# A change to a kernel

A Trainium2 kernel in Tile for eight cores. Each change is traced through the code before it is run; then its result is given, and at the end why.

## The inputs

From the reference program:

~~~python
D_MODEL = 1024
BATCH = 1
SEQ = 1024
DEPTH = 1
MEM_LEN = 256
SB_HEADS = 8
SB_HEAD_DIM = D_MODEL // 16
SB_WIDTH = SB_HEADS * SB_HEAD_DIM
SB_BLOCK = 128
RET_HEADS = 4
RET_QK_DIM = D_MODEL // 8
RET_V_DIM = 2 * RET_QK_DIM
RET_QK_WIDTH = RET_HEADS * RET_QK_DIM
RET_V_WIDTH = RET_HEADS * RET_V_DIM
RET_CHUNK = 128
ROPE_BASE = 10000.0
N_BRANCHES = 2
OFF_SB_Q = 0
OFF_SB_K = OFF_SB_Q + SB_WIDTH
OFF_SB_V = OFF_SB_K + SB_WIDTH
OFF_RET_Q = OFF_SB_V + SB_WIDTH
OFF_RET_K = OFF_RET_Q + RET_QK_WIDTH
OFF_RET_V = OFF_RET_K + RET_QK_WIDTH
OFF_RET_G = OFF_RET_V + RET_V_WIDTH
OFF_GATE = OFF_RET_G + RET_V_WIDTH
IN_WIDTH = OFF_GATE + N_BRANCHES * D_MODEL
MEM_HEADS = 4
MEM_HEAD_DIM = D_MODEL // MEM_HEADS
FFN_HIDDEN = -(-8 * D_MODEL // (3 * 256)) * 256
DN_ALPHA = (2.0 * DEPTH) ** 0.25
DN_BETA = (8.0 * DEPTH) ** -0.25
LN_EPS = 1e-5
kernel_name = "hybrid_stickbreak_retention_deepnorm"
_drawn_inputs = setup_float32
def setup_float32(seed: int = 0) -> dict:
    key = jax.random.key(0)
    ks = jax.random.split(key, 24)
    nrm = lambda k, shape: jax.random.normal(k, shape, jnp.float32)
    def dense(k, fan_in, fan_out, scale=1.0):
        return nrm(k, (DEPTH, fan_in, fan_out)) * (fan_in ** -0.5) * scale
    gain = lambda k: 1.0 + 0.02 * nrm(k, (DEPTH, D_MODEL))
    bias = lambda k, n: 0.02 * nrm(k, (DEPTH, n))
    col_scale = jnp.concatenate([
        jnp.ones((OFF_SB_V,), jnp.float32),
        jnp.full((SB_WIDTH,), DN_BETA, jnp.float32),
        jnp.ones((2 * RET_QK_WIDTH,), jnp.float32),
        jnp.full((RET_V_WIDTH,), DN_BETA, jnp.float32),
        jnp.ones((RET_V_WIDTH + N_BRANCHES * D_MODEL,), jnp.float32)])
    mem_kv_scale = jnp.concatenate([jnp.ones((D_MODEL,), jnp.float32),
                                    jnp.full((D_MODEL,), DN_BETA, jnp.float32)])
    return {
        "x": nrm(ks[0], (BATCH, SEQ, D_MODEL)),
        "mem": nrm(ks[1], (BATCH, MEM_LEN, D_MODEL)),
        "w_in": dense(ks[2], D_MODEL, IN_WIDTH) * col_scale,
        "b_gate": bias(ks[3], N_BRANCHES * D_MODEL),
        "w_sb_o": dense(ks[4], SB_WIDTH, D_MODEL),
        "w_ret_o": dense(ks[5], RET_V_WIDTH, D_MODEL),
        "w_mix_o": dense(ks[6], D_MODEL, D_MODEL, DN_BETA),
        "ln1_g": gain(ks[7]),
        "ln1_b": bias(ks[8], D_MODEL),
        "w_mem_q": dense(ks[9], D_MODEL, D_MODEL),
        "w_mem_kv": dense(ks[10], D_MODEL, 2 * D_MODEL) * mem_kv_scale,
        "w_mem_o": dense(ks[11], D_MODEL, D_MODEL, DN_BETA),
        "ln2_g": gain(ks[12]),
        "ln2_b": bias(ks[13], D_MODEL),
        "w_ffn_in": dense(ks[14], D_MODEL, 2 * FFN_HIDDEN, DN_BETA),
        "w_ffn_out": dense(ks[15], FFN_HIDDEN, D_MODEL, DN_BETA),
        "ln3_g": gain(ks[16]),
        "ln3_b": bias(ks[17], D_MODEL),
    }
def setup_float32(seed=0):
    import zlib
    import numpy as np
    out = dict(_drawn_inputs(seed))
    spreads = {}
    factors = {'b_gate': 38.346,
     'ln1_g': 7.769,
     'ln1_b': 8.092,
     'ln2_g': 7.929,
     'ln2_b': 7.542,
     'ln3_g': 8.162,
     'ln3_b': 8.212}
    for name, (base, spread) in spreads.items():
        noise = np.random.default_rng([zlib.crc32(name.encode()), seed]).standard_normal(out[name].shape)
        drawn = base * np.exp(spread * noise) if base else spread * noise
        out[name] = __import__('jax').numpy.asarray(drawn.astype(out[name].dtype))
    for name, factor in factors.items():
        out[name] = (out[name] * factor).astype(out[name].dtype)
    return out
def setup_inputs():
    return {k: jnp.asarray(v).astype(jnp.bfloat16) for k, v in setup_float32(0).items()}
~~~

## The kernel

This version passes the check below. Parts that the changes do not touch are left out, as marked.

~~~python
import math
import ml_dtypes
import numpy as np
import concourse.bass as bass
from concourse import mybir
from concourse.libnrt import PhysicalAddress, get_dma_mask_from_physical, logical_to_physical_core_id
BF = mybir.dt.bfloat16
F32 = mybir.dt.float32
ACT = mybir.ActivationFunctionType
ALU = mybir.AluOpType
AX = mybir.AxisListType
ALPHA = 2.0 ** 0.25
EPS = 1e-5
GROUPS = [list(range(8))]
def input_shard_spec():
    return {}
def _chip(arm):
    base = arm.logical - arm.logical % 8
    return arm.logical % 8, [logical_to_physical_core_id(base + r, arm.node_id_4, trn_type="TRN2") for r in range(8)]
def _engines(src, dsts, per):
    free, got = 0xFFFF, {}
    for d in sorted(dsts, key=lambda d: bin(get_dma_mask_from_physical(src, d)).count("1")):
        ok = [e for e in range(16) if (free & get_dma_mask_from_physical(src, d)) >> e & 1][:per]
        assert len(ok) == per
        got[d] = sum(1 << e for e in ok)
        free &= ~got[d]
    return got
def _send_all(tc, cc, sem, pieces_of):
    for arm in tc.SwitchCoreId([mybir.EngineType.Pool]):
        rank, phys = _chip(arm)
        masks = _engines(phys[rank], phys, 2)
        transfers = []
        for r in range(8):
            pa = PhysicalAddress.from_phys(phys[r])
            transfers.append(bass.RemoteDMATransfer(
                dma_engine_mask=masks[phys[r]],
                pieces=[([a], [bass.Dst(b, rid=pa.rid, pnc=pa.pnc, write_sem=sem.sem)]) for a, b in pieces_of(rank, r)],
            ))
        cc.remote_dma_fused(transfers)
def _send_pair(tc, cc, sem, pieces):
    for arm in tc.SwitchCoreId([mybir.EngineType.Pool]):
        rank, phys = _chip(arm)
        peer = phys[rank ^ 1]
        pa = PhysicalAddress.from_phys(peer)
        cc.remote_dma_fused([bass.RemoteDMATransfer(
            dma_engine_mask=_engines(phys[rank], [peer], 8)[peer],
            pieces=[([a], [bass.Dst(b, rid=pa.rid, pnc=pa.pnc, write_sem=sem.sem)]) for a, b in pieces])])
    cc.wait_inc(sem, 8, acquire=[b for _, b in pieces])
def _consts():
    bf = ml_dtypes.bfloat16
    i = np.arange(128)
    ident = np.eye(128, dtype=np.float32)
    maskneg = np.where(i[None, :] >= i[:, None], -1e30, 0.0)
    mask01 = (i[None, :] >= i[:, None]).astype(np.float32)
    ones = np.ones((128, 128), np.float32)
    hi = np.float32(bf(ALPHA))
    lo = np.float32(bf(ALPHA - float(hi)))
    misc = np.concatenate([ident, maskneg, ones / 1024, ones / 256, ident * hi, ident * lo], 1).astype(bf)
    half = 64
    inv = (1.0 / (np.float32(10000.0) ** (np.arange(half, dtype=np.float32) / np.float32(half)))).astype(np.float32)
    ang = (np.arange(1024, dtype=np.float32)[:, None] * inv[None, :]).astype(np.float32)
    cos = np.cos(ang).T
    sin = np.sin(ang).T
    rope = np.concatenate([np.concatenate([cos, cos], 0), np.concatenate([sin, -sin], 0)], 1).astype(bf)
    lg = np.log1p(-np.exp2(-5.0 - np.arange(4, dtype=np.float64)))
    pos = np.arange(1024, dtype=np.float64)
    ksc = np.exp(lg[:, None] * (512.0 - pos)[None, :]) * (128.0 ** -0.5)
    ksc = ksc.reshape(4, 8, 128).transpose(0, 2, 1).astype(np.float32)
    isc = np.exp(lg[:, None] * (pos - 512.0)[None, :]).astype(bf)
    dec = np.where(mask01 > 0, np.exp(lg[:, None, None] * (i[None, None, :] - i[None, :, None])), 0.0) * (128.0 ** -0.5)
    return misc, rope, ksc, isc, dec.astype(np.float32)
def kernel(tc, ins, outs):
# ... lines 73 to 80 left out
    PE, AC = mybir.EngineType.PE, mybir.EngineType.Activation
# ... lines 82 to 85 left out
    w_in_k = kt(w_in)
    pid = nc.sync.partition_id()
    head2 = pid // 2
    half = pid % 2
    tl = tc.sbuf_pool(name="tl", bufs=1)
    ra = tc.sbuf_pool(name="ringA", bufs=10)
    pp = tc.psum_pool(name="ps", bufs=1)
    with tl as tl, ra as ringA, pp as psp, tc.manual_schedule(engines={PE, AC}):
        def ps(shape, dt=F32, tag="g", bufs=4):
            return psp.tile(shape, dt, name="ps", tag=tag, bufs=bufs)
        def slot(ring):
            return ring.tile([128, 8, 512], BF, name="wr", tag="wr")
        def load_cols(ring, w_k, c0, n=512):
            t = slot(ring)
            nc.sync.dma_start(out=t[:, :, 0:n], in_=w_k[:, :, c0:c0 + n])
            return t
        def load_after(ins_, load):
            tc.add_manual_dep(load.ins, ins_.ins.name, mybir.DependencyInfo(mybir.DependencyClass.Sync, mybir.DependencyReason.DATA), reason="an exchange first")
        def copy(e, out, in_):
            return nc.scalar.copy(out, in_) if e == "A" else nc.vector.tensor_copy(out, in_)
        def transpose_rows(dst, src, e):
            p = ps([128, 8, 128], BF, "t", 2)
            for k in range(8):
                nc.tensor.transpose(p[:, k, :], src[:, k * 128:(k + 1) * 128], ident)
            return copy(e, dst, p[:])
        def lin1(w, src, mn=4):
            p = ps([128, 4, 128])
            for m in range(mn):
                for k in range(8):
                    nc.tensor.matmul(p[:, m, :], w[:, k, m * 128:(m + 1) * 128], src[:, k, :], start=k == 0, stop=k == 7)
            return p
        def linT(dst_fn, wch, src, kn=8):
            for hf in range(len(wch)):
                p = ps([128, 4, 128])
                for m in range(4):
                    for k in range(kn):
                        nc.tensor.matmul(p[:, m, :], wch[hf][:, k, m * 128:(m + 1) * 128], src[:, k, :], start=k == 0, stop=k == kn - 1)
                dst_fn(hf, p)
        nc.scalar.preload_act_table_set("sigmoid_and_others")
        sbT = tl.tile([128, 4, 128], BF, name="sbT")
        rtT = tl.tile([128, 8, 128], BF, name="rtT")
        kv = tl.tile([128, 8, 512], BF, name="kv")
        gate = tl.tile([128, 16, 128], BF, name="gate")
        sg = tl.tile([128, 8, 128], BF, name="sg")
        xoT = tl.tile([128, 8, 128], BF, name="xoT")
        vT = tl.tile([128, 48], F32, name="vT")
        nbg = tl.tile([128, 16], F32, name="nbg")
        epsc = tl.tile([128, 1], F32, name="epsc")
        nc.gpsimd.memset(epsc[:], EPS)
        ln3 = tl.tile([128, 2, 1024], BF, name="ln3")
        misc = tl.tile([128, 6, 128], BF, name="misc")
        ident, maskneg, mean1024, mean256, aI, aIlo = (misc[:, i, :] for i in range(6))
        with tc.sbuf_pool(name="p1", bufs=1) as p1:
            nc.sync.dma_start(out=misc[:], in_=misc_d[:, :].rearrange("p (a b) -> p a b", b=128))
            send_sb = p1.tile([64, 8, 128], BF, name="send_sb")
            send_rt = p1.tile([128, 8, 128], BF, name="send_rt")
            send_kv = p1.tile([128, 512], BF, name="send_kv")
            xT = p1.tile([128, 8, 1024], BF, name="xT")
            wsbqk = p1.tile([128, 8, 2, 64], BF, name="wsbqk")
            wvv = p1.tile([128, 8, 192], BF, name="wvv")
            wrqk = p1.tile([128, 8, 2, 128], BF, name="wrqk")
            xr = []
            for r in range(8):
                t = p1.tile([128, 1024], BF, name="xr", bufs=4)
                nc.sync.dma_start(out=t[:], in_=x[r * 128:(r + 1) * 128, :])
                xr.append(t)
                transpose_rows(xT[:, :, r * 128:(r + 1) * 128], t, "AV"[r % 2]) if r < 4 else None
                if r == 3:
                    for t in range(2):
                        nc.sync.dma_start(out=wsbqk[:, :, t, :], in_=w_in_k[:, :, bass.ds(pid * 64 + t * 512, 64)])
                    nc.sync.dma_start(out=wvv[:, :, 0:64], in_=w_in_k[:, :, bass.ds(pid * 64 + 1024, 64)])
                    nc.sync.dma_start(out=wvv[:, :, 64:192], in_=w_in_k[:, :, bass.ds(pid * 128 + 2560, 128)])
            for t in range(2):
                nc.sync.dma_start(out=wrqk[:, :, t, :], in_=w_in_k[:, :, bass.ds(head2 * 128 + 1536 + t * 512, 128)])
            rope = p1.tile([128, 2, 1024], BF, name="rope")
            nc.sync.dma_start(out=rope[:], in_=rope_d[:, :].rearrange("p (a b) -> p a b", a=2))
            ksc = p1.tile([128, 8], F32, name="ksc")
            nc.sync.dma_start(out=ksc[:], in_=ksc_d[bass.ds(head2, 1), :, :].rearrange("o p c -> (o p) c"))
            isc = p1.tile([128, 1024], BF, name="isc")
            nc.sync.dma_start(out=isc[:], in_=isc_d[bass.ds(head2, 1), :].broadcast_to([128, 1024]))
            dec = p1.tile([128, 128], F32, name="dec")
            nc.sync.dma_start(out=dec[:], in_=dec_d[bass.ds(head2, 1), :, :].rearrange("o p c -> (o p) c"))
            vecs = tl.tile([48, 128], BF, name="vecs")
# ... lines 169 to 171 left out
            for r in range(2):
                mr = p1.tile([128, 1024], BF, name="xr", bufs=4)
# ... lines 174 to 179 left out
            for t in range(2):
                nc.sync.dma_start(out=wmkv[:, :, t, :], in_=w_mkv_k[:, :, bass.ds(pid * 128 + t * 1024, 128)])
            xo = p1.tile([128, 1024], BF, name="xr", bufs=4)
            nc.sync.dma_start(out=xo[:], in_=x[bass.ds(pid * 128, 128), :])
            wg = [load_cols(ringA, w_in_k, 3584 + i * 512) for i in range(2)]
            wgates = [load_cols(ringA, w_in_k, 4608 + i * 512) for i in range(4)]
            qT = p1.tile([128, 1024], BF, name="qT")
            kT = p1.tile([128, 1024], BF, name="kT")
            nc.gpsimd.memset(qT[64:128, :], 0.0)
            nc.gpsimd.memset(kT[64:128, :], 0.0)
            vsb = p1.tile([128, 8, 64], BF, name="vsb")
            vrt = p1.tile([128, 8, 128], BF, name="vrt")
            def XT(r):
                transpose_rows(xT[:, :, r * 128:(r + 1) * 128], xr[r], "AV"[r % 2])
            def QK(c):
                p = ps([128, 512])
                for k in range(8):
                    nc.tensor.matmul(p[:], wsbqk[:, k, :, :], xT[:, k, c * 512:(c + 1) * 512], start=k == 0, stop=k == 7)
                nc.vector.tensor_scalar(qT[0:64, c * 512:(c + 1) * 512], p[0:64, :], 0.125, None, ALU.mult)
                nc.scalar.copy(kT[0:64, c * 512:(c + 1) * 512], p[64:128, :])
            def VV(r):
                p = ps([128, 2, 256])
                for j in range(2):
                    for k in range(8):
                        nc.tensor.matmul(p[:, j, 0:192], xT[:, k, (r + j) * 128:(r + j + 1) * 128], wvv[:, k, :], start=k == 0, stop=k == 7)
                nc.vector.tensor_copy(vsb[:, r:r + 2, :], p[:, :, 0:64])
                nc.scalar.copy(vrt[:, r:r + 2, :], p[:, :, 64:192])
            W, WT = {}, {}
            def Z(i):
                K = (i + 1) * 128
                beta = p1.tile([128, 1024], BF, name="beta", bufs=3)
                rem = p1.tile([128, 1024], F32, name="rem", bufs=3)
                for c in range(0, K, 512):
                    n = min(512, K - c)
                    last = c + n == K
                    p = ps([128, 512], F32, "z", 2)
                    nc.tensor.matmul(p[:, 0:n], qT[:, i * 128:(i + 1) * 128], kT[:, c:c + n], start=True, stop=not last)
                    if last:
                        nc.tensor.matmul(p[:, n - 128:n], ident, maskneg, start=False, stop=True)
                    nc.scalar.activation(rem[:, c:c + n], p[:, 0:n], ACT.Sigmoid, scale=-1.0)
                    nc.scalar.activation(beta[:, c:c + n], p[:, 0:n], ACT.Sigmoid)
                R = p1.tile([128, 1024], BF, name="R", bufs=3)
                nc.gpsimd.memset(R[:, K - 1:K], 1.0)
                nc.vector.tensor_tensor_scan(R[:, K - 2::-1], rem[:, K - 1:0:-1], rem[:, K - 1:0:-1], 1.0, ALU.mult, ALU.min)
                if i < 4 or i > 5:
                    nc.gpsimd.tensor_tensor(beta[:, 0:K], beta[:, 0:K], R[:, 0:K], ALU.mult)
                else:
                    nc.vector.tensor_tensor(beta[:, 0:K], beta[:, 0:K], R[:, 0:K], ALU.mult)
                W[i] = beta
            def T(i, e):
                p = ps([128, 8, 128], BF, "t", 2)
                for j in range(i + 1):
                    nc.tensor.transpose(p[:, j, :], W[i][:, j * 128:(j + 1) * 128], ident)
                wT = p1.tile([128, 8, 128], BF, name="wT", bufs=2)
                WT[i] = wT
                return copy(e, wT[:, 0:i + 1, :], p[:, 0:i + 1, :])
            def PV(i):
                po = ps([64, 128])
                for j in range(i + 1):
                    nc.tensor.matmul(po[:], vsb[:, j, :], WT[i][:, j, :], start=j == 0, stop=j == i)
                nc.vector.tensor_copy(send_sb[:, i, :], po[:])
            rq = p1.tile([128, 1024], BF, name="rq")
            rk = p1.tile([128, 1024], BF, name="rk")
            rqs = p1.tile([128, 1024], BF, name="rqs")
            def RP(t, c):
                dst = (rq, rk)[t]
                sl = slice(c * 512, (c + 1) * 512)
                p = ps([128, 512])
                for k in range(8):
                    nc.tensor.matmul(p[:], wrqk[:, k, t, :], xT[:, k, sl], start=k == 0, stop=k == 7)
                raw = p1.tile([128, 512], BF, name="rraw", bufs=2)
                nc.scalar.copy(raw[:], p[:])
                ta = p1.tile([128, 512], BF, name="ra", bufs=2)
                tb = p1.tile([128, 512], BF, name="rb", bufs=2)
                nc.vector.tensor_tensor(tb[0:64, :], raw[64:128, :], rope[64:128, 1, sl], ALU.mult)
                nc.vector.tensor_tensor(tb[64:128, :], raw[0:64, :], rope[0:64, 1, sl], ALU.mult)
                nc.gpsimd.tensor_tensor(ta[:], raw[:], rope[:, 0, sl], ALU.mult)
                nc.vector.tensor_tensor(dst[:, sl], ta[:], tb[:], ALU.add)
                if t == 0:
                    nc.gpsimd.tensor_tensor(rqs[:, sl], rq[:, sl], isc[:, sl], ALU.mult)
            krow = p1.tile([128, 8, 128], BF, name="krow")
            st = p1.tile([128, 8, 128], BF, name="st")
            state = p1.tile([128, 7, 128], BF, name="state")
            def KR():
                p = ps([128, 8, 128], BF, "t", 2)
                for j in range(7):
                    nc.tensor.transpose(p[:, j, :], rk[:, j * 128:(j + 1) * 128], ident)
                nc.vector.tensor_tensor(krow[:, 0:7, :], p[:, 0:7, :], ksc[:, 0:7].unsqueeze(2).broadcast_to([128, 7, 128]), ALU.mult)
            def SD(h):
                p = ps([128, 4, 128])
                for a in range(4):
                    n = h * 4 + a
                    nc.tensor.matmul(p[:, a, :], rk[:, n * 128:(n + 1) * 128], rq[:, n * 128:(n + 1) * 128], start=True, stop=True)
                nc.vector.tensor_tensor(st[:, h * 4:h * 4 + 4, :], p[:], dec[:].unsqueeze(1).broadcast_to([128, 4, 128]), ALU.mult)
            def SN():
                for h in range(2):
                    ns = range(4) if h == 0 else range(4, 7)
                    p = ps([128, 4, 128])
                    for n in ns:
                        for j in range(n + 1):
                            nc.tensor.matmul(p[:, n % 4, :], krow[:, j, :], vrt[:, j, :], start=j == 0, stop=j == n)
                    nc.scalar.copy(state[:, ns[0]:ns[-1] + 1, :], p[:, 0:len(ns), :])
            def RO(h):
                p = ps([128, 4, 128])
                for a in range(4):
                    n = h * 4 + a
                    nc.tensor.matmul(p[:, a, :], vrt[:, n, :], st[:, n, :], start=True, stop=n == 0)
                    if n:
                        nc.tensor.matmul(p[:, a, :], state[:, n - 1, :], rqs[:, n * 128:(n + 1) * 128], start=False, stop=True)
                copy("AV"[h], send_rt[:, h * 4:h * 4 + 4, :], p[:])
            def MT():
                return [transpose_rows(memT[:, :, r * 128:(r + 1) * 128], memr[r], "AV"[r]) for r in range(2)][1]
            def MK():
                p = ps([128, 512])
                for k in range(8):
                    nc.tensor.matmul(p[:, 0:256], wmkv[:, k, 0, :], memT[:, k, :], start=k == 0, stop=k == 7)
                for m in range(2):
                    for k in range(8):
                        nc.tensor.matmul(p[:, 256 + m * 128:384 + m * 128], memT[:, k, m * 128:(m + 1) * 128], wmkv[:, k, 1, :], start=k == 0, stop=k == 7)
                nc.vector.tensor_copy(send_kv[:], p[:])
            def xo_vecs():
                transpose_rows(xoT[:], xo, "A")
                pv = ps([128, 64], BF, "t", 2)
                nc.tensor.transpose(pv[:, 0:48], vecs[:], ident[0:48, 0:48])
                nc.vector.tensor_copy(vT[:], pv[:, 0:48])
                nc.vector.tensor_scalar(nbg[:], pv[:, 0:16], -1.0, None, ALU.mult)
            def G(hf, by_exp=False):
                p = lin1(wgates[hf], xoT)
                gs = gate[:, hf * 4:hf * 4 + 4, :]
                if not by_exp:
                    for m in range(4):
                        last = nc.scalar.activation(gate[:, hf * 4 + m, :], p[:, m, :], ACT.Sigmoid, bias=vT[:, hf * 4 + m:hf * 4 + m + 1])
                    return last
                e = tl.tile([128, 4, 128], F32, name="sgt")
                for m in range(4):
                    nc.scalar.activation(e[:, m, :], p[:, m, :], ACT.Exp, bias=nbg[:, hf * 4 + m:hf * 4 + m + 1], scale=-1.0)
                nc.scalar.activation(e[:], e[:], ACT.Ln, bias=1.0)
                nc.scalar.activation(gs, e[:], ACT.Exp, scale=-1.0)
            def SG(hf):
                p = lin1(wg[hf], xoT)
                t = tl.tile([128, 4, 128], F32, name="sgt")
                nc.scalar.activation(t[:], p[:], ACT.Sigmoid)
                nc.vector.tensor_tensor(sg[:, hf * 4:(hf + 1) * 4, :], p[:], t[:], ALU.mult)
            QK(0); VV(0); XT(4); Z(0); VV(2); XT(5); Z(1); XT(6); Z(2); XT(7); Z(3); T(0, "V"); QK(1); T(1, "A"); PV(0); VV(4); VV(6)
            Z(7); T(2, "V"); PV(1); RP(1, 0); T(3, "A"); PV(2); Z(6); PV(3); RP(1, 1); Z(5); MT(); T(7, "A"); RP(0, 0); PV(7); Z(4); MK()
            ca = tc.collective(replica_groups=GROUPS, shared_outs=[kv[:], sbT[:], rtT[:]], sems=2)
            cc = ca.__enter__()
            _send_all(tc, cc, cc.sems[0], lambda rank, r: [(send_kv[:], kv[:, rank, :])])
            cc.wait_inc(cc.sems[0], 16, acquire=[kv[:]])
            xo_vecs(); after_kv = T(6, "A"); RP(0, 1); PV(6); SG(0); KR(); T(5, "A"); SN(); SD(0); PV(5); SD(1); SG(1); T(4, "A"); RO(0); PV(4); RO(1)
            after_send = G(0)
            G(1)
            nc.scalar.preload_act_table_set("natural_log_exp_and_others")
            _send_all(tc, cc, cc.sems[1], lambda rank, r: [
                (send_rt[:, r, :], rtT[:, rank, :]),
                (send_sb[:, r, :], sbT[(rank % 2) * 64:(rank % 2) * 64 + 64, rank // 2, :])])
            cc.wait_inc(cc.sems[1], 16, acquire=[sbT[:], rtT[:]])
            ca.__exit__(None, None, None)
        with tc.sbuf_pool(name="tl2", bufs=1, reuse_waits="tile") as tl2, tc.sbuf_pool(name="ringB", bufs=7, reuse_waits="tile") as ringB:
            def a2(name):
                return tl2.tile([128, 8, 128], BF, name=name, tag="a2", bufs=6)
            def f2(name, shape):
                return tl2.tile(shape, F32, name=name, tag="f2" + str(math.prod(shape) // 65536), bufs=3)
            hT = tl2.tile([128, 2, 11, 128], BF, name="hT")
            wsbo_t = slot(ringA)
            wsbo = wsbo_t[:].rearrange("p (k h) c -> p k (h c)", h=2)
            load_after(after_kv, nc.sync.dma_start(out=wsbo, in_=kt(ins["w_sb_o"][0])))
            wro = [load_cols(ringA, kt(ins["w_ret_o"][0]), i * 512) for i in range(2)]
            wmix0 = slot(ringA)
            load_after(after_send, nc.sync.dma_start(out=wmix0[:], in_=kt(ins["w_mix_o"][0])[:, :, 0:512]))
            wmix = [wmix0, load_cols(ringA, kt(ins["w_mix_o"][0]), 512)]
            wmq = [load_cols(ringB, kt(ins["w_mem_q"][0]), i * 512) for i in range(2)]
            wmo = [load_cols(ringB, kt(ins["w_mem_o"][0]), i * 512) for i in range(2)]
# ... lines 353 to 364 left out
            for g in range(3):
                n = 4 if g < 2 else 3
                t = slot(order[6 + g])
                tv = t[:].rearrange("p (a h) c -> p a (h c)", h=2)
                nc.sync.dma_start(out=tv[:, 0:n, :], in_=ins["w_ffn_out"][0][bass.ds(half * 1408 + g * 512, n * 128), :].rearrange("(k p) c -> p k c", p=128))
                wfo.append(tv)
            def rstd_of(dst, var):
                nc.scalar.activation(dst, var, ACT.Ln, bias=epsc[:])
                nc.scalar.activation(dst, dst, ACT.Exp, scale=-0.5)
            rt2 = a2("rt2")
            nc.vector.tensor_tensor(rt2[:], rtT[:], rtT[:], ALU.mult)
            pm = ps([128, 4, 128], F32, "z", 2)
            pq = ps([128, 4, 128], F32, "z", 2)
            for src, p in ((rtT, pm), (rt2, pq)):
                for h in range(4):
                    for e in range(2):
                        nc.tensor.matmul(p[:, h, :], mean256, src[:, 2 * h + e, :], start=e == 0, stop=e == 1)
            msq = f2("msq", [128, 4, 128])
            nc.scalar.activation(msq[:], pm[:], ACT.Square)
            tn = tl2.tile([128, 4, 2, 128], F32, name="tn", tag="f4", bufs=2)
            bc2 = lambda a, n=4: a.unsqueeze(2).broadcast_to([128, n, 2, 128])
            r4 = rtT[:].rearrange("p (h e) c -> p h e c", e=2)
            nc.vector.tensor_tensor(tn[:], r4, bc2(pm[:]), ALU.subtract)
            var = f2("var", [128, 4, 128])
            nc.vector.tensor_tensor(var[:], pq[:], msq[:], ALU.subtract)
            rs = f2("rs", [128, 4, 128])
            rstd_of(rs[:], var[:])
            yr = a2("yr")
            tnf = tn[:].rearrange("p h e c -> p (h e) c")
            nc.vector.tensor_tensor(tnf, tnf, sg[:], ALU.mult)
            for hf in range(2):
                nc.vector.tensor_tensor(yr[:, 4 * hf:4 * hf + 4, :].rearrange("p (h e) c -> p h e c", e=2), tn[:, 2 * hf:2 * hf + 2], bc2(rs[:, 2 * hf:2 * hf + 2, :], 2), ALU.mult)
            G(2, True)
            G(3, True)
            mi = a2("mi")
            y_sb = tl2.tile([128, 8, 128], F32, name="ysb", tag="f4", bufs=2)
            linT(lambda hf, p: nc.vector.tensor_tensor(y_sb[:, hf * 4:(hf + 1) * 4, :], p[:], gate[:, hf * 4:(hf + 1) * 4, :], ALU.mult), [wsbo[:, :, 0:512], wsbo[:, :, 512:1024]], sbT, kn=4)
            def ret_out(hf, p):
                t = f2("rot", [128, 4, 128])
                for q in range(2):
                    s = slice(q * 2, q * 2 + 2)
                    ss = slice(hf * 4 + q * 2, hf * 4 + q * 2 + 2)
                    nc.vector.tensor_tensor(t[:, s, :], p[:, s, :], gate[:, 8 + ss.start:8 + ss.stop, :], ALU.mult)
                    nc.vector.tensor_tensor(mi[:, ss, :], y_sb[:, ss, :], t[:, s, :], ALU.add)
            linT(ret_out, wro, yr)
            def warm(n):
                p = ps([128, 512])
                for _ in range(n):
                    nc.tensor.matmul(p[:], ident, misc[:, 0:4, :], start=True, stop=True)
            def residual(src):
                p = [ps([128, 512], F32, "z", 2) for _ in range(2)]
                for k in range(8):
                    o = slice((k % 4) * 128, (k % 4 + 1) * 128)
                    nc.tensor.matmul(p[k // 4][:, o], src[:, k, :], aI, start=k % 4 == 0, stop=False, skip_group_check=True)
                    nc.tensor.matmul(p[k // 4][:, o], src[:, k, :], aIlo, start=False, stop=False, skip_group_check=True)
                return p
            def rows_mm(p, wch, src, ks, cs=(0, 1), last=False):
                for k in ks:
                    for c in cs:
                        nc.tensor.matmul(p[c][:], src[:, k, :], wch[c][:, k, :], start=False, stop=last and k == ks[-1], skip_group_check=True)
            def ln_stats(p, st6):
                mv = tl2.tile([128, 2], F32, name="mv")
                nc.vector.bn_aggr(mv[:], st6[:])
                rs = tl2.tile([128, 1], F32, name="rs3")
                rstd_of(rs[:], mv[:, 1:2])
                return mv, rs
            def rows_ln(dst, p, wch, src, gi, bi):
                st6 = tl2.tile([128, 2, nc.vector.BN_STATS_DIM], F32, name="st6")
                for c in range(2):
                    rows_mm(p, wch, src, (6, 7), (c,), True)
                    nc.vector.bn_stats(st6[:, c, :], p[c][:])
                warm(4)
                mv, rs = ln_stats(p, st6)
                nmr = tl2.tile([128, 1], F32, name="nmr")
                nc.vector.scalar_tensor_tensor(nmr[:], mv[:, 0:1], -1.0, rs[:], ALU.mult, ALU.mult)
                yb = a2("yb")[:].rearrange("p a b -> p (a b)")
                nc.vector.tensor_scalar(yb[:, 0:512], p[0][:], mv[:, 0:1], rs[:, 0:1], ALU.subtract, ALU.mult)
                nc.scalar.activation(yb[:, 512:1024], p[1][:], ACT.Identity, scale=rs[:, 0:1], bias=nmr[:, 0:1])
                for c in range(2):
                    t = ps([128, 4, 128], BF, "t", 2)
                    for m in range(4):
                        nc.tensor.transpose(t[:, m, :], yb[:, (c * 4 + m) * 128:(c * 4 + m + 1) * 128], ident)
                    for m in range(4):
                        k = c * 4 + m
                        g, b = vT[:, gi + k:gi + k + 1], vT[:, bi + k:bi + k + 1]
                        if c:
                            nc.scalar.activation(dst[:, k, :], t[:, m, :], ACT.Identity, scale=g, bias=b)
                        else:
                            nc.vector.tensor_scalar(dst[:, k, :], t[:, m, :], g, b, ALU.mult, ALU.add)
            KORD = (0, 4, 1, 5, 2, 6, 3, 7)
            def cols_mm(banks, per, w_of, src, after):
                M = len(banks) * per
                for k in KORD[:4]:
                    for m in range(M):
                        nc.tensor.matmul(banks[m // per][:, m % per, :], w_of(m, k), src[:, k, :], start=k == 0 and m % per == 0, stop=False, skip_group_check=True)
                for m in range(M):
                    for k in KORD[4:]:
                        nc.tensor.matmul(banks[m // per][:, m % per, :], w_of(m, k), src[:, k, :], start=False, stop=k == 7, skip_group_check=True)
                    after(m)
            x1T = a2("x1T")
            px = residual(xoT)
            rows_mm(px, wmix, mi, range(6))
            rows_ln(x1T, px, wmix, mi, 16, 24)
            mq = a2("mq")
            P = a2("P")[:].rearrange("p (a b) c -> p a (b c)", b=2)
            pT = a2("pT")[:].rearrange("p (a b) c -> p a b c", b=2)
            oT = a2("oT")
            mx = tl2.tile([128, 4], F32, name="mx")
            nmx = tl2.tile([128, 4], F32, name="nmx")
            sm = tl2.tile([128, 4], F32, name="sm")
            rc = tl2.tile([128, 4], F32, name="rc")
            def scores(h):
                p = ps([128, 256])
                for d in range(2):
                    nc.tensor.matmul(p[:], mq[:, 2 * h + d, :], kv[:, 2 * h + d, 0:256], start=d == 0, stop=d == 1)
                hs = slice(h, h + 1)
                nc.vector.reduce_max(mx[:, hs], p[:], AX.X)
                nc.vector.tensor_scalar(nmx[:, hs], mx[:, hs], -0.0625, None, ALU.mult)
                pe = f2("pe", [128, 256])
                nc.scalar.activation(pe[:], p[:], ACT.Exp, bias=nmx[:, hs], scale=0.0625, accum_out=sm[:, hs])
                nc.vector.reciprocal(rc[:, hs], sm[:, hs])
                nc.vector.tensor_scalar(P[:, h, :], pe[:], rc[:, hs], None, ALU.mult)
            def probs_t(h):
                p = ps([128, 2, 128], BF, "t", 2)
                for m in range(2):
                    nc.tensor.transpose(p[:, m, :], P[:, h, m * 128:(m + 1) * 128], ident)
                copy("AV"[h % 2], pT[:, h, :, :], p[:])
            def mem_o(h):
                p = ps([128, 2, 128])
                for e in range(2):
                    for m in range(2):
                        nc.tensor.matmul(p[:, e, :], kv[:, 2 * h + e, 256 + m * 128:384 + m * 128], pT[:, h, m, :], start=m == 0, stop=m == 1)
                copy("VA"[h % 2], oT[:, 2 * h:2 * h + 2, :], p[:])
            mqp = [ps([128, 2, 128]) for _ in range(4)]
            def mq_out(m):
                if m % 2:
                    copy("AV"[m // 2 % 2], mq[:, m - 1:m + 1, :], mqp[m // 2][:])
                if m in (3, 5):
                    scores((m - 3) // 2)
# ... lines 504 to 521 left out
            ev = [slot(ringB) for _ in range(2)]
            cx = tc.collective(replica_groups=GROUPS, shared_outs=[xpT[:], got, ev[0][:], ev[1][:]], sems=4)
            cc = cx.__enter__()
            _send_pair(tc, cc, cc.sems[0], [(x2T[:], xpT[:])])
            def ffn_act(o, g, p, n=2):
                t = tl2.tile([128, 2, 128], F32, name="fsi", bufs=2)
                nc.scalar.activation(t[:, 0:n, :], p[:, 0:n, :], ACT.Silu)
                nc.vector.tensor_tensor(hT[:, o, 2 * g:2 * g + n, :], t[:, 0:n, :], p[:, n:2 * n, :], ALU.mult)
            nc.scalar.preload_act_table_set("silu_and_others")
            for o, src in ((0, x2T), (1, xpT)):
                pf = [ps([128, 4, 128]) for _ in range(2)]
                cols_mm(pf, 4, lambda m, k: wfi[m // 4][:, k, (m % 4) * 128:(m % 4 + 1) * 128], src, lambda m: ffn_act(o, m // 4, pf[m // 4]) if m % 4 == 3 else None)
                for g in range(2, 6):
                    ffn_act(o, g, lin1(wfi[g], src, 4 if g < 5 else 2), 2 if g < 5 else 1)
            nc.scalar.preload_act_table_set("natural_log_exp_and_others")
            py = residual(x2T)
            pp_ = [ps([128, 512]) for _ in range(2)]
            part = a2("part")[:].rearrange("p a b -> p (a b)")
            def ffn_out(o, p, c, ks, first, last):
                for k in ks:
                    nc.tensor.matmul(p[c][:], hT[:, o, k, :], wfo[k // 4][:, k % 4, c * 512:(c + 1) * 512], start=first and k == 0, stop=last and k == ks[-1], skip_group_check=True)
# ... lines 543 to 546 left out
            st6 = tl2.tile([128, 2, nc.vector.BN_STATS_DIM], F32, name="st6")
# ... lines 548 to 554 left out
            yz = tl2.tile([128, 1024], F32, name="yz", tag="f4", bufs=2)
# ... lines 556 to 561 left out
            for arm in tc.SwitchCoreId([mybir.EngineType.Pool]):
                rank, phys = _chip(arm)
                if rank == 0:
                    n = sum(bin(get_dma_mask_from_physical(phys[r], phys[0])).count("1") for r in range(1, 8))
                    for c in range(2):
                        cc.wait_inc(cc.sems[2 + c], n, acquire=[ev[c][:]])
                else:
                    pa = PhysicalAddress.from_phys(phys[0])
# ... lines 570 to 579 left out
~~~

## The check

Each version is built for the chip and then run in the instruction-level simulator with its race detector on. The run must end, and the outputs must be finite and agree with the reference within bounds. A version can fail by a data race, a semaphore race, a deadlock, NaN or inf, wrong values, a read of memory that it has not written, or a refusal by the build. The simulator fills memory that was never written with NaN and refuses most reads of bytes that still belong to an earlier tile. Tile gives a tile its slot at its first write; tiles of one tag take their slots in the order in which the code first writes them, while other ready work may be reordered; a deadlock over slots is found when the kernel is built.

## Change 1, to the kernel above

~~~diff
--- before.py
+++ after.py
@@ -37,6 +37,15 @@
                 pieces=[([a], [bass.Dst(b, rid=pa.rid, pnc=pa.pnc, write_sem=sem.sem)]) for a, b in pieces_of(rank, r)],
             ))
         cc.remote_dma_fused(transfers)
+def _send_qk(tc, cc, sem, src, dst):
+    for arm in tc.SwitchCoreId([mybir.EngineType.Pool]):
+        rank, phys = _chip(arm)
+        to = [phys[rank], phys[rank ^ 1]]
+        masks = _engines(phys[rank], to, 8)
+        cc.remote_dma_fused([bass.RemoteDMATransfer(
+            dma_engine_mask=masks[d],
+            pieces=[([src], [bass.Dst(dst[:, rank % 2, :], rid=PhysicalAddress.from_phys(d).rid, pnc=PhysicalAddress.from_phys(d).pnc, write_sem=sem.sem)])]) for d in to])
+    cc.wait_inc(sem, 16, acquire=[dst[:]])
 def _send_pair(tc, cc, sem, pieces):
     for arm in tc.SwitchCoreId([mybir.EngineType.Pool]):
         rank, phys = _chip(arm)
@@ -53,9 +62,7 @@
     maskneg = np.where(i[None, :] >= i[:, None], -1e30, 0.0)
     mask01 = (i[None, :] >= i[:, None]).astype(np.float32)
     ones = np.ones((128, 128), np.float32)
-    hi = np.float32(bf(ALPHA))
-    lo = np.float32(bf(ALPHA - float(hi)))
-    misc = np.concatenate([ident, maskneg, ones / 1024, ones / 256, ident * hi, ident * lo], 1).astype(bf)
+    misc = np.concatenate([ident, maskneg, ones / 1024, ones / 256, ], 1).astype(bf)
     half = 64
     inv = (1.0 / (np.float32(10000.0) ** (np.arange(half, dtype=np.float32) / np.float32(half)))).astype(np.float32)
     ang = (np.arange(1024, dtype=np.float32)[:, None] * inv[None, :]).astype(np.float32)
@@ -132,31 +139,42 @@
         nbg = tl.tile([128, 16], F32, name="nbg")
         epsc = tl.tile([128, 1], F32, name="epsc")
         nc.gpsimd.memset(epsc[:], EPS)
+        epsa = tl.tile([128, 1], F32, name="epsa")
+        nc.gpsimd.memset(epsa[:], EPS / ALPHA ** 2)
         ln3 = tl.tile([128, 2, 1024], BF, name="ln3")
-        misc = tl.tile([128, 6, 128], BF, name="misc")
-        ident, maskneg, mean1024, mean256, aI, aIlo = (misc[:, i, :] for i in range(6))
+        misc = tl.tile([128, 4, 128], BF, name="misc")
+        ident, maskneg, mean1024, mean256 = (misc[:, i, :] for i in range(4))
+        IA = 1.0 / ALPHA
         with tc.sbuf_pool(name="p1", bufs=1) as p1:
             nc.sync.dma_start(out=misc[:], in_=misc_d[:, :].rearrange("p (a b) -> p a b", b=128))
             send_sb = p1.tile([64, 8, 128], BF, name="send_sb")
             send_rt = p1.tile([128, 8, 128], BF, name="send_rt")
             send_kv = p1.tile([128, 512], BF, name="send_kv")
+            send_qk = p1.tile([128, 1024], BF, name="send_qk")
             xT = p1.tile([128, 8, 1024], BF, name="xT")
             wsbqk = p1.tile([128, 8, 2, 64], BF, name="wsbqk")
             wvv = p1.tile([128, 8, 192], BF, name="wvv")
-            wrqk = p1.tile([128, 8, 2, 128], BF, name="wrqk")
+            wrqk = p1.tile([128, 8, 128], BF, name="wrqk")
+            idle = p1.tile([128, 512], BF, name="idle")
+            nc.vector.memset(idle[:], 0.0)
+            pw = ps([128, 512])
+            def warm0(n):
+                for _ in range(n):
+                    nc.tensor.matmul(pw[:], idle[:, 0:128], idle[:], start=True, stop=True)
+            warm0(5)
             xr = []
             for r in range(8):
                 t = p1.tile([128, 1024], BF, name="xr", bufs=4)
                 nc.sync.dma_start(out=t[:], in_=x[r * 128:(r + 1) * 128, :])
                 xr.append(t)
                 transpose_rows(xT[:, :, r * 128:(r + 1) * 128], t, "AV"[r % 2]) if r < 4 else None
+                warm0(1) if r < 4 else None
                 if r == 3:
                     for t in range(2):
                         nc.sync.dma_start(out=wsbqk[:, :, t, :], in_=w_in_k[:, :, bass.ds(pid * 64 + t * 512, 64)])
                     nc.sync.dma_start(out=wvv[:, :, 0:64], in_=w_in_k[:, :, bass.ds(pid * 64 + 1024, 64)])
                     nc.sync.dma_start(out=wvv[:, :, 64:192], in_=w_in_k[:, :, bass.ds(pid * 128 + 2560, 128)])
-            for t in range(2):
-                nc.sync.dma_start(out=wrqk[:, :, t, :], in_=w_in_k[:, :, bass.ds(head2 * 128 + 1536 + t * 512, 128)])
+            nc.sync.dma_start(out=wrqk[:], in_=w_in_k[:, :, bass.ds(head2 * 128 + half * 512 + 1536, 128)])
             rope = p1.tile([128, 2, 1024], BF, name="rope")
             nc.sync.dma_start(out=rope[:], in_=rope_d[:, :].rearrange("p (a b) -> p a b", a=2))
             ksc = p1.tile([128, 8], F32, name="ksc")
@@ -182,7 +200,6 @@
             xo = p1.tile([128, 1024], BF, name="xr", bufs=4)
             nc.sync.dma_start(out=xo[:], in_=x[bass.ds(pid * 128, 128), :])
             wg = [load_cols(ringA, w_in_k, 3584 + i * 512) for i in range(2)]
-            wgates = [load_cols(ringA, w_in_k, 4608 + i * 512) for i in range(4)]
             qT = p1.tile([128, 1024], BF, name="qT")
             kT = p1.tile([128, 1024], BF, name="kT")
             nc.gpsimd.memset(qT[64:128, :], 0.0)
@@ -238,25 +255,24 @@
                 for j in range(i + 1):
                     nc.tensor.matmul(po[:], vsb[:, j, :], WT[i][:, j, :], start=j == 0, stop=j == i)
                 nc.vector.tensor_copy(send_sb[:, i, :], po[:])
-            rq = p1.tile([128, 1024], BF, name="rq")
-            rk = p1.tile([128, 1024], BF, name="rk")
+            rqk = p1.tile([128, 2, 1024], BF, name="rqk")
+            rq, rk = rqk[:, 0, :], rqk[:, 1, :]
             rqs = p1.tile([128, 1024], BF, name="rqs")
-            def RP(t, c):
-                dst = (rq, rk)[t]
+            def RP(c):
                 sl = slice(c * 512, (c + 1) * 512)
                 p = ps([128, 512])
                 for k in range(8):
-                    nc.tensor.matmul(p[:], wrqk[:, k, t, :], xT[:, k, sl], start=k == 0, stop=k == 7)
+                    nc.tensor.matmul(p[:], wrqk[:, k, :], xT[:, k, sl], start=k == 0, stop=k == 7)
                 raw = p1.tile([128, 512], BF, name="rraw", bufs=2)
                 nc.scalar.copy(raw[:], p[:])
                 ta = p1.tile([128, 512], BF, name="ra", bufs=2)
                 tb = p1.tile([128, 512], BF, name="rb", bufs=2)
                 nc.vector.tensor_tensor(tb[0:64, :], raw[64:128, :], rope[64:128, 1, sl], ALU.mult)
                 nc.vector.tensor_tensor(tb[64:128, :], raw[0:64, :], rope[0:64, 1, sl], ALU.mult)
-                nc.gpsimd.tensor_tensor(ta[:], raw[:], rope[:, 0, sl], ALU.mult)
-                nc.vector.tensor_tensor(dst[:, sl], ta[:], tb[:], ALU.add)
-                if t == 0:
-                    nc.gpsimd.tensor_tensor(rqs[:, sl], rq[:, sl], isc[:, sl], ALU.mult)
+                nc.vector.tensor_tensor(ta[:], raw[:], rope[:, 0, sl], ALU.mult)
+                return nc.vector.tensor_tensor(send_qk[:, sl], ta[:], tb[:], ALU.add)
+            def RQS():
+                nc.vector.tensor_tensor(rqs[:], rq, isc[:], ALU.mult)
             krow = p1.tile([128, 8, 128], BF, name="krow")
             st = p1.tile([128, 8, 128], BF, name="st")
             state = p1.tile([128, 7, 128], BF, name="state")
@@ -297,12 +313,14 @@
                     for k in range(8):
                         nc.tensor.matmul(p[:, 256 + m * 128:384 + m * 128], memT[:, k, m * 128:(m + 1) * 128], wmkv[:, k, 1, :], start=k == 0, stop=k == 7)
                 nc.vector.tensor_copy(send_kv[:], p[:])
-            def xo_vecs():
+            def XO():
                 transpose_rows(xoT[:], xo, "A")
+            def VECS():
                 pv = ps([128, 64], BF, "t", 2)
                 nc.tensor.transpose(pv[:, 0:48], vecs[:], ident[0:48, 0:48])
                 nc.vector.tensor_copy(vT[:], pv[:, 0:48])
                 nc.vector.tensor_scalar(nbg[:], pv[:, 0:16], -1.0, None, ALU.mult)
+            wgates = [slot(ringA) for _ in range(4)]
             def G(hf, by_exp=False):
                 p = lin1(wgates[hf], xoT)
                 gs = gate[:, hf * 4:hf * 4 + 4, :]
@@ -320,13 +338,14 @@
                 t = tl.tile([128, 4, 128], F32, name="sgt")
                 nc.scalar.activation(t[:], p[:], ACT.Sigmoid)
                 nc.vector.tensor_tensor(sg[:, hf * 4:(hf + 1) * 4, :], p[:], t[:], ALU.mult)
-            QK(0); VV(0); XT(4); Z(0); VV(2); XT(5); Z(1); XT(6); Z(2); XT(7); Z(3); T(0, "V"); QK(1); T(1, "A"); PV(0); VV(4); VV(6)
-            Z(7); T(2, "V"); PV(1); RP(1, 0); T(3, "A"); PV(2); Z(6); PV(3); RP(1, 1); Z(5); MT(); T(7, "A"); RP(0, 0); PV(7); Z(4); MK()
-            ca = tc.collective(replica_groups=GROUPS, shared_outs=[kv[:], sbT[:], rtT[:]], sems=2)
+            QK(0); VV(0); XT(4); Z(0); VV(2); XT(5); Z(1); XT(6); Z(2); XT(7); Z(3); T(0, "V"); QK(1); VECS(); T(1, "A"); PV(0); RP(0); RP(1)
+            ca = tc.collective(replica_groups=GROUPS, shared_outs=[rqk[:], kv[:], sbT[:], rtT[:]], sems=3)
             cc = ca.__enter__()
+            _send_qk(tc, cc, cc.sems[2], send_qk[:], rqk)
+            Z(7); T(2, "V"); PV(1); VV(4); after_qk = T(3, "A"); PV(2); Z(6); VV(6); PV(3); Z(5); MT(); T(7, "A"); MK()
             _send_all(tc, cc, cc.sems[0], lambda rank, r: [(send_kv[:], kv[:, rank, :])])
             cc.wait_inc(cc.sems[0], 16, acquire=[kv[:]])
-            xo_vecs(); after_kv = T(6, "A"); RP(0, 1); PV(6); SG(0); KR(); T(5, "A"); SN(); SD(0); PV(5); SD(1); SG(1); T(4, "A"); RO(0); PV(4); RO(1)
+            RQS(); PV(7); Z(4); XO(); after_kv = T(6, "A"); SG(0); KR(); PV(6); SD(0); T(5, "A"); SD(1); SN(); PV(5); SG(1); T(4, "A"); RO(0); PV(4); RO(1)
             after_send = G(0)
             G(1)
             nc.scalar.preload_act_table_set("natural_log_exp_and_others")
@@ -341,6 +360,8 @@
             def f2(name, shape):
                 return tl2.tile(shape, F32, name=name, tag="f2" + str(math.prod(shape) // 65536), bufs=3)
             hT = tl2.tile([128, 2, 11, 128], BF, name="hT")
+            for i in range(4):
+                load_after(after_qk, nc.sync.dma_start(out=wgates[i][:], in_=w_in_k[:, :, 4608 + i * 512:5120 + i * 512]))
             wsbo_t = slot(ringA)
             wsbo = wsbo_t[:].rearrange("p (k h) c -> p k (h c)", h=2)
             load_after(after_kv, nc.sync.dma_start(out=wsbo, in_=kt(ins["w_sb_o"][0])))
@@ -368,13 +389,20 @@
                 tv = t[:].rearrange("p (a h) c -> p a (h c)", h=2)
                 nc.sync.dma_start(out=tv[:, 0:n, :], in_=ins["w_ffn_out"][0][bass.ds(half * 1408 + g * 512, n * 128), :].rearrange("(k p) c -> p k c", p=128))
                 wfo.append(tv)
-            def rstd_of(dst, var):
-                nc.scalar.activation(dst, var, ACT.Ln, bias=epsc[:])
+            def rstd_of(dst, var, eps):
+                nc.scalar.activation(dst, var, ACT.Ln, bias=eps[:])
                 nc.scalar.activation(dst, dst, ACT.Exp, scale=-0.5)
+            def residual(src):
+                p = [ps([128, 512], F32, "z", 2) for _ in range(2)]
+                for k in range(8):
+                    o = slice((k % 4) * 128, (k % 4 + 1) * 128)
+                    nc.tensor.matmul(p[k // 4][:, o], src[:, k, :], ident, start=k % 4 == 0, stop=False, skip_group_check=True)
+                return p
+            px = residual(xoT)
             rt2 = a2("rt2")
             nc.vector.tensor_tensor(rt2[:], rtT[:], rtT[:], ALU.mult)
-            pm = ps([128, 4, 128], F32, "z", 2)
-            pq = ps([128, 4, 128], F32, "z", 2)
+            pm = ps([128, 4, 128])
+            pq = ps([128, 4, 128])
             for src, p in ((rtT, pm), (rt2, pq)):
                 for h in range(4):
                     for e in range(2):
@@ -388,7 +416,7 @@
             var = f2("var", [128, 4, 128])
             nc.vector.tensor_tensor(var[:], pq[:], msq[:], ALU.subtract)
             rs = f2("rs", [128, 4, 128])
-            rstd_of(rs[:], var[:])
+            rstd_of(rs[:], var[:], epsc)
             yr = a2("yr")
             tnf = tn[:].rearrange("p h e c -> p (h e) c")
             nc.vector.tensor_tensor(tnf, tnf, sg[:], ALU.mult)
@@ -398,26 +426,19 @@
             G(3, True)
             mi = a2("mi")
             y_sb = tl2.tile([128, 8, 128], F32, name="ysb", tag="f4", bufs=2)
-            linT(lambda hf, p: nc.vector.tensor_tensor(y_sb[:, hf * 4:(hf + 1) * 4, :], p[:], gate[:, hf * 4:(hf + 1) * 4, :], ALU.mult), [wsbo[:, :, 0:512], wsbo[:, :, 512:1024]], sbT, kn=4)
+            linT(lambda hf, p: nc.vector.scalar_tensor_tensor(y_sb[:, hf * 4:(hf + 1) * 4, :], p[:], IA, gate[:, hf * 4:(hf + 1) * 4, :], ALU.mult, ALU.mult), [wsbo[:, :, 0:512], wsbo[:, :, 512:1024]], sbT, kn=4)
             def ret_out(hf, p):
                 t = f2("rot", [128, 4, 128])
                 for q in range(2):
                     s = slice(q * 2, q * 2 + 2)
                     ss = slice(hf * 4 + q * 2, hf * 4 + q * 2 + 2)
-                    nc.vector.tensor_tensor(t[:, s, :], p[:, s, :], gate[:, 8 + ss.start:8 + ss.stop, :], ALU.mult)
+                    nc.vector.scalar_tensor_tensor(t[:, s, :], p[:, s, :], IA, gate[:, 8 + ss.start:8 + ss.stop, :], ALU.mult, ALU.mult)
                     nc.vector.tensor_tensor(mi[:, ss, :], y_sb[:, ss, :], t[:, s, :], ALU.add)
             linT(ret_out, wro, yr)
             def warm(n):
                 p = ps([128, 512])
                 for _ in range(n):
                     nc.tensor.matmul(p[:], ident, misc[:, 0:4, :], start=True, stop=True)
-            def residual(src):
-                p = [ps([128, 512], F32, "z", 2) for _ in range(2)]
-                for k in range(8):
-                    o = slice((k % 4) * 128, (k % 4 + 1) * 128)
-                    nc.tensor.matmul(p[k // 4][:, o], src[:, k, :], aI, start=k % 4 == 0, stop=False, skip_group_check=True)
-                    nc.tensor.matmul(p[k // 4][:, o], src[:, k, :], aIlo, start=False, stop=False, skip_group_check=True)
-                return p
             def rows_mm(p, wch, src, ks, cs=(0, 1), last=False):
                 for k in ks:
                     for c in cs:
@@ -426,7 +447,7 @@
                 mv = tl2.tile([128, 2], F32, name="mv")
                 nc.vector.bn_aggr(mv[:], st6[:])
                 rs = tl2.tile([128, 1], F32, name="rs3")
-                rstd_of(rs[:], mv[:, 1:2])
+                rstd_of(rs[:], mv[:, 1:2], epsa)
                 return mv, rs
             def rows_ln(dst, p, wch, src, gi, bi):
                 st6 = tl2.tile([128, 2, nc.vector.BN_STATS_DIM], F32, name="st6")
@@ -462,7 +483,6 @@
                         nc.tensor.matmul(banks[m // per][:, m % per, :], w_of(m, k), src[:, k, :], start=False, stop=k == 7, skip_group_check=True)
                     after(m)
             x1T = a2("x1T")
-            px = residual(xoT)
             rows_mm(px, wmix, mi, range(6))
             rows_ln(x1T, px, wmix, mi, 16, 24)
             mq = a2("mq")
@@ -494,7 +514,10 @@
                 for e in range(2):
                     for m in range(2):
                         nc.tensor.matmul(p[:, e, :], kv[:, 2 * h + e, 256 + m * 128:384 + m * 128], pT[:, h, m, :], start=m == 0, stop=m == 1)
-                copy("VA"[h % 2], oT[:, 2 * h:2 * h + 2, :], p[:])
+                if h % 2:
+                    nc.scalar.activation(oT[:, 2 * h:2 * h + 2, :], p[:], ACT.Copy, scale=IA)
+                else:
+                    nc.vector.tensor_scalar(oT[:, 2 * h:2 * h + 2, :], p[:], IA, None, ALU.mult)
             mqp = [ps([128, 2, 128]) for _ in range(4)]
             def mq_out(m):
                 if m % 2:
@@ -526,7 +549,7 @@
             def ffn_act(o, g, p, n=2):
                 t = tl2.tile([128, 2, 128], F32, name="fsi", bufs=2)
                 nc.scalar.activation(t[:, 0:n, :], p[:, 0:n, :], ACT.Silu)
-                nc.vector.tensor_tensor(hT[:, o, 2 * g:2 * g + n, :], t[:, 0:n, :], p[:, n:2 * n, :], ALU.mult)
+                nc.vector.scalar_tensor_tensor(hT[:, o, 2 * g:2 * g + n, :], t[:, 0:n, :], IA, p[:, n:2 * n, :], ALU.mult, ALU.mult)
             nc.scalar.preload_act_table_set("silu_and_others")
             for o, src in ((0, x2T), (1, xpT)):
                 pf = [ps([128, 4, 128]) for _ in range(2)]
~~~

### Trace

1. Hunks in the diff's order.
- `_send_qk`: new exchange with self and `rank ^ 1`, semaphore `sems[2]`, waits for 16.
- `_consts`: `misc` goes from 6 to 4 blocks of 128.
- Setup: new `epsa`; `misc` tile [128,4,128]; new `send_qk` and `idle`; `wrqk` halved; `pw` in PSUM tag "g"; `warm0` matmuls.
- `wgates` loads removed at the old place.
- `rqk` replaces `rq`/`rk`; `RP(c)` writes `send_qk`; `RQS` is split off.
- `xo_vecs` becomes `XO` and `VECS`; `wgates = [slot(ringA) for _ in range(4)]` with no load.
- New issue order; the collective opens earlier with `sems=3`.
- In the `tl2` block, four DMAs into `wgates[i]`.
- `rstd_of` takes eps; `residual` moves up and uses `ident`; `pm`/`pq` move from tag "z" to "g".
- `IA` factors in `y_sb`, `ret_out`, `mem_o` and `ffn_act`.

2. `_send_qk` counts. `masks = _engines(phys[rank], to, 8)` gives two disjoint sets of eight engines. In `_send_all`, two engines per destination and eight senders match a wait of 16, so each engine adds 1. Here a core receives 8 from itself and 8 from its partner: 16, the value waited for. Could the self mask leave fewer than eight? Destinations with the fewest allowed engines pick first, and `assert len(ok) == per` guards it. The physical masks are not printed. `sems[2]` has one wait and no other sender.

3. Contents of `rqk`. Core pid loads columns `head2*128 + half*512 + 1536`. pid 0: 1536, q of head 0. pid 1: 2048, which is OFF_RET_K, k of head 0. pid 7: 384+512+1536 = 2432, k of head 3. Each writes `dst[:, rank % 2, :]`, so q is in block 0 and k in block 1, as `rq, rk = rqk[:, 0, :], rqk[:, 1, :]` reads. Both blocks are written before the wait with `acquire=[dst[:]]` ends, and `RQS`, `KR` and `SD` are later. `send_qk` has both halves from `RP(0); RP(1)` before the send. Closed.

4. `misc` and the warm-up. `misc_d` holds 512 columns if declared from the constant; the declaration is left out. `_consts` concatenates four 128-column blocks, and `warm` reads `misc[:, 0:4, :]`, still inside. `idle` is set by `nc.vector.memset(idle[:], 0.0)` before `warm0(5)`. `pw` takes one "g" bank of four and is never read; its last matmul comes at r == 3, so later "g" tiles are not starved.

5. `RP` operands. `raw[64:128]` with `rope[64:128]`, and `raw[0:64]` with `rope[0:64]`: the two SBUF inputs start in equal quadrants. `ta` moves from GpSimd to Vector with all starts at 0. Legal.

6. Issue order and ring slots. `beta` has 3 slots. Z(0), Z(1), Z(2), Z(3) are issued before T(0): the fourth `beta` waits for T(0). T(0) is on PE behind Z(3)'s matmuls, which need only a "z" bank, and its copy is on Vector; nothing in it waits for Z(3)'s activations, so it proceeds. Z(7) needs T(1), Z(6) needs T(2), Z(5) needs T(3), Z(4) needs T(7); each is issued earlier. `wT` has 2: T(7), PV(7), T(6), PV(6), T(5), PV(5), T(4), PV(4) never hold more than two. VV(4) and VV(6) precede PV(5), PV(6), PV(7), SN and RO. No cycle.

7. `VECS()` runs after QK(1), with `vecs` loaded before; `vT` and `nbg` are ready before G. `XO()` precedes SG(0). Closed.

8. `wgates`. Question: who writes these bytes before G(0) reads them? The old line `wgates = [load_cols(ringA, w_in_k, 4608 + i * 512) ...]` allocated and loaded. Now `wgates = [slot(ringA) for _ in range(4)]` only names the tiles; `slot` has no DMA. Then, in code order:
- `after_send = G(0)` calls `lin1(wgates[0], xoT)`: 4 × 8 = 32 matmuls reading `w[:, k, m * 128:(m + 1) * 128]`, first with m=0, k=0, last with m=3, k=7.
- `G(1)` does the same with `wgates[1]`.
- The `_send_all` for rt/sb, its wait and `ca.__exit__` follow.
- Only then, in the `tl2` block, `load_after(after_qk, nc.sync.dma_start(out=wgates[i][:], ...))` for i = 0..3.

So for i = 0 and 1 the write comes after the read in the code.

9. Could the DMA still land first, as it needs only `after_qk` (T(3)'s copy)? That manual dependency bounds the DMA from below; it does not make G(0) wait for it. Dependencies come from access history in the order traced: a read followed by a write of the same tile is write-after-read, so the DMA waits for G(0), the reverse of what is meant. G(0) has no earlier writer and gets no wait on a load. A tile also gets its slot only at its first write, so at G(0) `wgates[0]` has no slot of its own. `wgates[2]` and `wgates[3]` are read by `G(2, True)` and `G(3, True)`, after the DMAs, and are sound.

10. Could a left-out part load them? The definition lies after the left-out lines of the p1 block, and everything from there to G(0) is printed. No writer exists. The bytes are unwritten (NaN in the simulator) or another tile's; either way a read of memory that G(0) has no right to. Whether the builder instead reports a scheduling cycle or refuses such a tile is not shown by the printed code.

11. Remaining places. `px = residual(xoT)` takes both "z" banks, and `pm`/`pq` now use "g", so no third "z" tile is wanted before `rows_ln` reads `px`. In `residual`, `start=k % 4 == 0` is the first matmul into each bank; the later columns find cleared bits and overwrite, as the Trainium skill says in "PSUM — Partial Sum Buffer". Arithmetic: x + y/α has the same normalised form as αx + y with eps/α², matching `epsa`; `oT`, `hT`, `y_sb` and `t` carry `IA` once each. `scalar_tensor_tensor` in the changed lines takes one PSUM tensor and one SBUF tensor, which is allowed. ScalarE `Copy` with an immediate scale reads PSUM legally.

12. Space: `send_qk` adds 2048 bytes, `idle` 1024, `wrqk` gives back 2048, `misc` gives back 512, `epsa` is tiny. Growth is about 0.5 KiB; no sum is needed.

13. Weighing. The only fault found is certain on every schedule: `G(0)` multiplies by `wgates[0]` before any line has written it, and `G(1)` repeats it. The exchange, rings, banks and rescaling close. The forecast is a read of never-written memory at G(0), with a build-time deadlock or a refusal as the less likely form of the same mistake.

Verdict before the run: it reads memory that it has not written, or goes out of bounds (chance of passing: 4 in 100).

### Result

The version read memory that it had not written, or went out of bounds.

~~~text
concourse.bass_interp.WorkerFailure: Worker process crashed during simulation: 1 (exit code 1), 2 (exit code 1), 3 (exit code 1), 4 (exit code 1), 5 (exit code 1), 6 (exit code 1), 7 (exit code 1), 8 (exit code 1)
Worker 1 raised RuntimeError: Attempt to read data for sbuf tensor wr_245 (id: 55) accessed memory that's uninitialized
(The other workers' errors are in this exception's `raised`, and on stderr.)
~~~

## Trying a fix

Steps 8 and 9 found it: `wr_245` carries the ring name `wr`, so it is likely `wgates[0]`, read by `G(0)` before its DMA is traced. Worker 1 is quoted alone. A repair that keeps `load_after(after_qk, ...)` must trace all four loads after `after_qk` exists and before `G(0)`.

~~~diff
--- before.py
+++ after.py
@@ -344,4 +344,6 @@
             _send_qk(tc, cc, cc.sems[2], send_qk[:], rqk)
             Z(7); T(2, "V"); PV(1); VV(4); after_qk = T(3, "A"); PV(2); Z(6); VV(6); PV(3); Z(5); MT(); T(7, "A"); MK()
+            for i in range(4):
+                load_after(after_qk, nc.sync.dma_start(out=wgates[i][:], in_=w_in_k[:, :, 4608 + i * 512:5120 + i * 512]))
             _send_all(tc, cc, cc.sems[0], lambda rank, r: [(send_kv[:], kv[:, rank, :])])
             cc.wait_inc(cc.sems[0], 16, acquire=[kv[:]])
@@ -361,6 +363,4 @@
                 return tl2.tile(shape, F32, name=name, tag="f2" + str(math.prod(shape) // 65536), bufs=3)
             hT = tl2.tile([128, 2, 11, 128], BF, name="hT")
-            for i in range(4):
-                load_after(after_qk, nc.sync.dma_start(out=wgates[i][:], in_=w_in_k[:, :, 4608 + i * 512:5120 + i * 512]))
             wsbo_t = slot(ringA)
             wsbo = wsbo_t[:].rearrange("p (k h) c -> p k (h c)", h=2)
~~~

Each gate tile now has a traced writer ahead of all its readers, so `G(0)` and `G(1)` wait for the loads. The first writes in the ring keep their order: `mslot` (which holds `wmkv`), two `wg`, four `wgates`, then `wsbo_t`; at most seven of ten slots are in use at the move, and no space is added. The loads wait for T(3), which needs none of them. A race in the new exchange, hidden until now, is the main remaining risk. Chance of passing: 84 in 100.

The patched version passed the check.

The run confirms that a traced load above `G(0)` ends the uninitialized read, and that no race or space fault was hidden behind it; it was not run on a chip. "must trace all four loads" before `G(0)` is too strong: `wgates[2]` and `wgates[3]` are first read by `G(2, True)` and `G(3, True)`, so by the code moving the first two would do (not run). The patch cures the fault, keeps `load_after(after_qk, ...)` and gives up no part of the change.

## Why change 1 failed

The rule that decides the case is that a matmul's read of an SBUF tile needs an earlier write in traced order; a manual dependency on the later DMA holds no reader. It comes from the code and the check's description, and the runs confirm it. In the original kernel `load_cols` protected these lines by loading at the definition.

By the code a chip would be harmed too (not run): nothing loads the gate weights before `G(0)` and `G(1)`, which would multiply by whatever those bytes hold.

The trace in hindsight. Steps 8 and 9 decided it. Recounted, the 32 matmuls per gate, the 16 counts on `sems[2]`, column 2432 for pid 7 and the growth of 512 bytes, `epsa` aside, all hold. The result settles the doubt left in step 10: the build raised neither a cycle nor a refusal, and the simulator reported the read. Step 4 (declaration of `misc_d`), step 7 (`vecs` loaded earlier) and step 2 (the physical masks) rested on lines not printed; the patched version keeps all three and passes in the simulator.

To carry over. When a load is split from its tile's allocation and moved later, find the first reader of each tile in code order and check that the DMA is written above it; a manual dependency on the DMA delays the load and makes no reader wait.
